# A change to a kernel

A Trainium2 kernel in Tile. Each change is traced through the code before it is run; then its result is given, and at the end why.

## The inputs

From the reference program:

~~~python
D_MODEL = 1024
BATCH = 1
SEQ = 512
DEPTH = 2
GRID_W = 64
CTX_LEN = 256
CONV_WIDTH = 512
CONV_TAPS = 3
HG_WIDTH = 512
HG_HEADS = 4
HG_HEAD_DIM = HG_WIDTH // HG_HEADS
MIX_WIDTH = CONV_WIDTH + HG_WIDTH
PROJ_WIDTH = 3 * CONV_WIDTH + 5 * HG_WIDTH
PROJ_SPLITS = (CONV_WIDTH, 2 * CONV_WIDTH, 3 * CONV_WIDTH, 3 * CONV_WIDTH + HG_WIDTH, 3 * CONV_WIDTH + 2 * HG_WIDTH, 3 * CONV_WIDTH + 3 * HG_WIDTH, 3 * CONV_WIDTH + 4 * HG_WIDTH)
CTX_STATE_LO = 3 * CONV_WIDTH + HG_WIDTH
CTX_STATE_HI = 3 * CONV_WIDTH + 4 * HG_WIDTH
CHUNK = 16
N_GROUPS = 4
EXPERTS_PER_GROUP = 8
N_EXPERTS = N_GROUPS * EXPERTS_PER_GROUP
TOP_K = 2
D_EXPERT = 512
ROUTE_BLOCK = 128
N_MOD = 6
NORM_EPS = 1e-6
kernel_name = 'hybrid_conv_hgrn2_hmoe_dit'
_first_inputs = setup_inputs
_narrow_inputs = setup_inputs
~~~

The reference program's inputs, by name, type and shape:

~~~text
x: float32 [1, 512, 1024]
c: float32 [1, 1024]
ctx: float32 [1, 256, 1024]
c_ctx: float32 [1024]
norm_w: float32 [2, 2, 1024]
w_ada: float32 [2, 1024, 6144]
b_ada: float32 [2, 6144]
w_in: float32 [2, 1024, 4096]
conv_w: float32 [2, 3, 512]
conv_norm_w: float32 [2, 512]
hg_lb: float32 [2, 2, 512]
hg_norm_w: float32 [2, 128]
w_out: float32 [2, 1024, 1024]
w_rg: float32 [2, 1024, 4]
b_rg: float32 [2, 4]
w_re: float32 [2, 1024, 32]
b_re: float32 [2, 32]
w_e_gu: float32 [2, 32, 1024, 1024]
w_e_down: float32 [2, 32, 512, 1024]
final_norm_w: float32 [1024]
~~~

## The kernel

This version passes the check below. Parts that the changes do not touch are left out, as marked.

~~~python
import math
from contextlib import ExitStack
import concourse.bass as bass
import concourse.tile as tile
from concourse import mybir
from concourse.bass import ds
from concourse._compat import with_exitstack
F32 = mybir.dt.float32
F32R = mybir.dt.float32r
I32 = mybir.dt.int32
BF = mybir.dt.bfloat16
AF = mybir.ActivationFunctionType
# ... lines 13 to 16 left out
D = 1024
# ... lines 18 to 26 left out
class Backbone:
# ... lines 28 to 91 left out
    def setup_router(self, consts, tmp):
# ... lines 93 to 101 left out
        self.eid = consts.tile([1, 32], I32, name="eid")
# ... lines 103 to 153 left out
        for l in range(2):
# ... lines 155 to 174 left out
            self.rankb.append(b)
# ... lines 176 to 180 left out
            st["ps"] = ps.tile([128, 512], F32, name="ada", bufs=1)
# ... lines 182 to 194 left out
            nc.tensor.matmul(st["ps"][32 * j:32 * j + 32, :], self.sT[:, k, :], w[:, 512 * j:512 * j + 512],
                             start=k == 0, stop=k == 7)
# ... lines 197 to 199 left out
        nc.vector.tensor_add(row, st["ps"], row)
# ... lines 201 to 217 left out
    def rstd(self, pool, ss, n, width, bufs=2):
# ... lines 219 to 285 left out
    def proj_T(self, W, H, ps, ctx=True):
# ... lines 287 to 295 left out
    def proj_N(self, W, H, i, ps, group=range(4)):
# ... lines 297 to 320 left out
    def head(self, l, hd, K2, Q2, Dk, q, Vn, SG, pool, hg, ps):
        nc = self.nc
        last = l == 1
        TQ = SEQ if last else TOK
        nb = TQ // 128
        A = hg.tile([128, 4, 512], F32, name="Al", bufs=1)
        Ac = None if last else hg.tile([128, 2, 256], F32, name="Ac", bufs=1)
# ... lines 328 to 365 left out
        Acv = None if last else Ac[:]
# ... lines 367 to 385 left out
        if not last:
            nc.scalar.copy(vw(Acv, 0, [[384, 2], [1, 128]]), PA[:, 1, :256].rearrange(n3, a=2))
        for r in range(4):
            rr = slice(32 * r, 32 * r + 32)
            nc.vector.tensor_copy(vw(A[rr], 32 * r, [[640, 4], [1, 32]]), red[rr, :4, :])
            if not last:
# ... lines 392 to 402 left out
        if not last:
# ... lines 404 to 427 left out
        for lat in ((True,) if last else (True, False)):
# ... lines 429 to 448 left out
    def conv(self, l, cb, H, YC, CS, wcol, pool, wp, ps):
        nc = self.nc
        last = l == 1
        T = SEQ if last else TOK
        t = YC[:, cb, :T]
        W = self.split_w(wcol(4 + cb), wp)
        for p, r in self.proj_T(W, H, ps, not last):
# ... lines 456 to 460 left out
        for p, r in self.proj_T(W, H, ps, not last):
# ... lines 462 to 474 left out
        if not last:
# ... lines 476 to 479 left out
        for p, r in self.proj_T(W, H, ps, not last):
# ... lines 481 to 498 left out
    def mixer(self, l, ps, st, ms):
        tc, nc, io = self.tc, self.nc, self.io
        last = l == 1
        nt = 4 if last else 6
        T = 128 * nt
        TQ = SEQ if last else TOK
        win = io["w_in"][l]
        def pool(name, side):
            return tc.tile_pool(name=f"{name}{l}", bufs=1, side=side, reuse_waits="tile")
        with pool("hy", "right") as hy, pool("wp", "right") as wp, pool("sg", "right") as sgp:
# ... lines 509 to 554 left out
            with pool("p1", "right") as p1:
                ada = [(0, g, k) for g in (1, 2) for k in range(8)] + [(1, g, k) for g in range(3) for k in range(8)]
                if last:
# ... lines 558 to 576 left out
                def hproj(hd):
# ... lines 578 to 587 left out
                    for p, t in self.proj_T(W, H, ps, not last):
# ... lines 589 to 610 left out
                if l == 0:
                    self.stp.__exit__(None, None, None)
                    xp = st.enter_context(tc.tile_pool(name="x", bufs=1, side="left", reuse_waits="tile"))
                    self.X = xp.tile([128, 6, D], F32, name="X")
                    self.setup_router(xp, p1)
# ... lines 616 to 620 left out
                self.pre = [self.load_expert(32 * l + self.static[l][0], self.ring())]
# ... lines 622 to 664 left out
    def proj_out(self, l, hy, sgp, SG, YC, CS, p2, wp, ps):
# ... lines 666 to 700 left out
        for g, h in ((0, 0), (0, 1), (1, 0)):
            if h == 1:
                W.append(wo(1, 0))
            elif g == 1:
                W.append(wo(1, 1))
# ... lines 706 to 710 left out
        w3 = hy.tile([128, 3, 2, D], F32, name="HA")
        w1 = hy.tile([128, 2, D], F32, name="YC")
        self.pre.append(self.load_chunks(32 * l + self.static[l][1], range(4), [w3[:, 0], w3[:, 1], w3[:, 2], w1]))
        hTs = [wp.tile([128, 8, 128], F32, name="raw", bufs=self.raw_bufs) for _ in range(2)]
        rows = {}
        for s, tiles in streams:
# ... lines 717 to 758 left out
        self.pre.append(self.load_chunks(32 * l + self.static[l][2], (0,), [w3[:, 2]]))
    def route(self, l, pool, ps):
# ... lines 761 to 769 left out
        def ts(o, a, s1, s2, o0, o1=None):
            if o1 is None:
# ... lines 772 to 833 left out
        stat = self.static[l]
        ns = len(stat)
        sl = slice(stat[0], stat[0] + ns)
# ... lines 837 to 892 left out
        slot, blk = pf[:, 1], pf[:, 0]
# ... lines 894 to 908 left out
        ts(self.eid, rk[:1, 64:96], float(32 * l), None, OP.add)
# ... lines 910 to 916 left out
        of = T([1], p=32)
# ... lines 918 to 927 left out
        pg = T([nt])
        nc.vector.reduce_sum(pg, eg.rearrange("p (a b) -> p a b", b=4), axis=AX)
        nc.vector.reciprocal(pg, pg)
# ... lines 931 to 934 left out
        tt(self.G[:, 0, :nt], pg, den, OP.mult)
# ... lines 936 to 1009 left out
    def load_chunks(self, e, which, tiles, q=None):
# ... lines 1011 to 1014 left out
        for c, w in zip(which, tiles):
            src, r = (wgu, 256 * c) if c < 4 else (wdn, 256 * (c - 4))
            o = (q or self.nc.sync).dma_start(w, src[i, r:r + 256, :].rearrange("a (k p) f -> p (a k) f", p=128))
            if q is not None:
                self.tc.keep_in_program_order(o)
        return list(tiles)
    def ring(self, n=6):
        out = []
        for _ in range(n):
            pool, name = self.slots.pop(0)
            self.slots.append((pool, name))
            out.append(pool.tile([128, 2, D], F32, name=name))
        return out
    def load_expert(self, e, tiles):
        return self.load_chunks(e, range(6), tiles)
    def scatter(self, yb, idx, rows):
# ... lines 1031 to 1034 left out
        for o in self.scats:
            self.tc.declare_no_dep(st.ins, o.ins, reason="each row is written by one block")
        self.scats.append(st)
# ... lines 1038 to 1041 left out
    def rows_in(self, kind, idx, xb, pool, ps):
# ... lines 1043 to 1047 left out
        xT = []
        for a in range(0, w // 128, 4):
# ... lines 1050 to 1053 left out
            t = pool.tile([128, 4, 128], F32, name="xT", bufs=self.xT_bufs)
            nc.vector.tensor_copy(t[:, :n].rearrange("p a b -> p (a b)"), pt[:, :128 * n])
            xT.append(t)
        q = w // 128
        return [xT[(k % q) // 4][:, k % q % 4, kind * (k // q):kind * (k // q) + kind] for k in range(8)]
    def gate_up(self, kind, xT, c, gu, pg):
        nc = self.nc
        f = 128 // kind
        for k in (2 * c, 2 * c + 1):
            st, sp = k == 0, k == 7
            if f == 1:
                for u in range(2):
                    nc.tensor.matmul(pg[u], xT[k], gu[:, k % 2, 512 * u:512 * u + 512], start=st, stop=sp)
            else:
                w = D // f
                for u in range(f):
                    nc.tensor.matmul(pg[kind * u:kind * u + kind, :w], xT[k], gu[:, k % 2, w * u:w * u + w],
                                     start=st, stop=sp)
    def activate(self, kind, pg, pool, ps):
        nc = self.nc
        hT = pool.tile([128, 4, 128], F32, name="hT", bufs=2)
        if kind == 128:
            h = pool.tile([128, 512], F32, name="au", bufs=2)
            nc.scalar.activation(h, pg[0], AF.Sigmoid)
            nc.vector.tensor_mul(h, pg[0], h)
            nc.vector.tensor_mul(h, pg[1], h)
# ... lines 1080 to 1087 left out
        nc.scalar.copy(au[:, :w], pg[:, :w])
# ... lines 1089 to 1099 left out
    def down(self, kind, hT, dn, idx, pool, ps, last=False):
# ... lines 1101 to 1103 left out
        if len(idx) == 2:
            return self.down_here(kind, hT, dn, idx, pool, ps, last)
# ... lines 1106 to 1121 left out
        ms = pool.tile([128, 512], F32, name="au", bufs=2)
        for u in range(f):
            scale(slice(kind * u, kind * u + kind), w, slice(w * u, w * u + w))
        yb = pool.tile([128, 512], F32, name="ys", bufs=4)
        py = ps.tile([128, 512], F32, name="acc", bufs=3)
        for k in range(4):
            for u in range(f):
                nc.tensor.matmul(py[kind * u:kind * u + kind, :w], hT[k], dn[k // 2][:, k % 2, w * u:w * u + w],
                                 start=k == 0, stop=k == 3)
        nc.vector.tensor_mul(yb[:, :w], py[:, :w], ms[:, :w])
        self.scatter(yb[:, :w], idx, self.yb.rearrange("t (f d) -> (t f) d", f=f))
    def down_here(self, kind, hT, dn, idx, pool, ps, last):
        nc = self.nc
        tok, gate = idx
        f = 128 // kind
        w = D // f
        grp = self.groups.setdefault(kind, [])
        e = len(grp)
        if not grp:
            self.YB.append(self.YB.pop(0))
            self.into[kind] = self.YB[-1]
        YB = self.into[kind]
        grp.append(tok)
        if len(grp) == f:
            self.tokens(kind, pool)
        if f == 1:
            for h in range(2):
                c = slice(512 * h, 512 * h + 512)
                py = ps.tile([128, 512], F32, name="acc", bufs=3)
                for k in range(4):
                    nc.tensor.matmul(py, hT[k], dn[k // 2][:, k % 2, c], start=k == 0, stop=k == 3)
                nc.vector.scalar_tensor_tensor(YB[:, c], py, gate, self.m5[:, c], op0=OP.mult, op1=OP.mult)
        else:
            py = ps.tile([128, 512], F32, name="acc", bufs=3)
            part = [(slice(kind * ((e - u) % f), kind * ((e - u) % f) + kind), slice(w * u, w * u + w)) for u in range(f)]
            for k in range(4):
                if k == 2 and last:
                    for _ in range(10):
                        nc.tensor.matmul(ps.tile([128, 512], F32, name="pS", bufs=2), self.onesb,
                                         self.onesb[:, 0:1].to_broadcast([128, 512]), start=True, stop=True)
                for pr, c in part:
                    nc.tensor.matmul(py[pr, :w], hT[k], dn[k // 2][:, k % 2, c], start=k == 0, stop=k == 3)
            for pr, c in part:
                nc.vector.scalar_tensor_tensor(YB[pr, c], py[pr, :w], gate[pr], self.m5[pr, c], op0=OP.mult, op1=OP.mult)
        if len(grp) == f:
            self.merge(kind, ps)
    def tokens(self, kind, pool):
        nc = self.nc
        f = 128 // kind
        grp = self.groups[kind]
        tk = pool.tile([128, 4], F32, name="tk", bufs=2)
        if len(grp) < f:
            nc.vector.memset(tk, 4096.0)
        for g in range(f):
            pr = slice(kind * g, kind * g + kind)
            for u in range(f):
                e = (u + g) % f
                if e < len(grp):
                    nc.vector.tensor_copy(tk[pr, u:u + 1], grp[e][pr])
        for i in range(4):
            for u in range(f):
                nc.vector.tensor_scalar(self.OT[:, u, 128 * i:128 * i + 128], self.io128, 128.0 * i, tk[:, u:u + 1],
                                        op0=OP.add, op1=OP.is_equal)
    def merge(self, kind, ps):
        nc = self.nc
        f = 128 // kind
        w = D // f
        YB = self.into[kind]
        del self.groups[kind]
        n = min(w, 512)
        for i in range(4):
            if i % 2:
                pa = [ps.tile([128, 512], F32, name="acc", bufs=3) for _ in range(2)]
            else:
                t = ps.tile([128, 2, 512], F32, name="pA", bufs=1)
                pa = [t[:, 0, :], t[:, 1, :]]
            for c in range(0, D, n):
                nc.tensor.matmul(pa[c // 512][:, c % 512:c % 512 + n], self.OT[:, c // w, 128 * i:128 * i + 128],
                                 YB[:, c:c + n], start=True, stop=True)
            for h in range(2):
# ... lines 1202 to 1207 stand in the diff
        for j, (kind, ri, wi) in enumerate(units):
            if kind < 128:
                pg.append(ps.tile([128, 512], F32, name="acc", bufs=3))
            elif j == 0:
                p = ps.tile([128, 2, 512], F32, name="pA", bufs=1)
# ... lines 1213 to 1229 stand in the diff
        ts.append(ts.pop(0))
        return ts[-1]
    def units(self, l, r):
        out, f, n, p = [], self.col0[l][r], self.rooms[l][r], self.pair0[l][r]
        while n:
            kind = 128 if n >= 128 else 64 if n >= 64 else 32
            t, c = {128: (self.idx128, p), 64: (self.idx64, f), 32: (self.idx32, f)}[kind]
            g = getattr(self, f"gt{kind}")[:, :, c:c + 1]
            wi = t[:, 1, c:c + 1] if kind < 128 else [t[:, 1 + h, c:c + 1] for h in range(2)]
            wi = (getattr(self, f"tk{kind}")[:, c:c + 1], g[:, 0]) if l else (wi, g[:, 0], g[:, 1])
            out.append((kind, t[:, 0, c:c + 1], wi))
            n, f, p = n - kind, f + kind // 64, p + kind // 128
        return out
    def moe(self, l, stat, xp, mp, ps, ms2):
        tc, nc, io = self.tc, self.nc, self.io
        if l:
            self.m5 = mp.tile([128, D], F32, name="m5")
            self.spread(self.m5r, self.m5, ps)
            for i in range(2):
                self.YB.append(mp.tile([128, D], F32, name=f"YB{i}"))
# ... lines 1250 to 1277 stand in the diff
            cm = mp.tile([128, 33], F32, name="cm")
            nc.vector.tensor_scalar(cm[:, :32], self.prefix[:, 1:33], self.pcol[:, :1], None, op0=OP.is_le)
            nc.vector.reduce_sum(cm[:, 32:33], cm[:, :32], axis=AX)
            tp = ps.tile([128, 512], F32, name="pS", bufs=2)
            nc.tensor.transpose(tp[:1, :128], cm[:, 32:33], self.ident)
            ei = mp.tile([1, NOV], I32, name="ei")
            nc.vector.tensor_scalar(ei, tp[:1, :NOV], float(32 * l), None, op0=OP.add)
            tab = [ps.tile([128, 512], F32, name="acc", bufs=3) for _ in range(3)]
            nb = float(self.ncols[l])
            io = self.io128[:, :64].unsqueeze(1).to_broadcast([128, 2, 64])
            for c in range(2):
                for i in range(nt):
                    o = mp.tile([128, 512], F32, name="au", bufs=2)
                    nc.vector.tensor_scalar(o[:, :128].rearrange("p (f b) -> p f b", f=2), io,
                                            self.pf[:, 1, c, i:i + 1], None, op0=OP.is_equal)
                    ob, oT = o[:, 256:256 + NOV], o[:, 384:384 + NOV]
                    nc.vector.tensor_scalar(ob, self.io128[:, :NOV], nb, self.pf[:, 0, c, i:i + 1], op0=OP.add,
                                            op1=OP.is_equal)
                    nc.vector.tensor_scalar(oT, ob, self.val[:, 0, i:i + 1], None, op0=OP.mult)
                    nc.vector.scalar_tensor_tensor(oT, ob, self.val[:, 1, i:i + 1], oT, op0=OP.mult, op1=OP.add)
                    nc.tensor.matmul(tab[0][:, :NOV], o[:, :128], oT, start=c + i == 0, stop=c == 1 and i == nt - 1)
                    nc.vector.tensor_scalar(oT, ob, self.G[:, c, i:i + 1], None, op0=OP.mult)
                    nc.tensor.matmul(tab[2][:, :NOV], o[:, :128], oT, start=c + i == 0, stop=c == 1 and i == nt - 1)
                    if c and not l:
                        nc.tensor.matmul(tab[1][:, :NOV], o[:, :128], ob, start=i == 0, stop=i == nt - 1)
            ti = mp.tile([128, 512], F32, name="au", bufs=2)
            c0, c1, c2, c3 = (ti[:, NOV * v:NOV * v + NOV] for v in range(4))
            if l:
                nc.vector.tensor_scalar(c1, tab[0][:, :NOV], 1024.0, None, op0=OP.add)
                nc.vector.tensor_copy(c2, tab[2][:, :NOV])
                nc.vector.memset(c3, 0.0)
            else:
                nc.vector.tensor_scalar(c3, tab[0][:, :NOV], 512.0 - 1024.0, None, op0=OP.is_ge)
                nc.vector.tensor_mul(c3, tab[2][:, :NOV], c3)
                nc.vector.tensor_sub(c2, tab[2][:, :NOV], c3)
                nc.vector.tensor_copy(c1, tab[1][:, :NOV])
                nc.vector.scalar_tensor_tensor(c1, tab[0][:, :NOV], 2.0, c1, op0=OP.mult, op1=OP.add)
                nc.vector.tensor_scalar(c1, c1, 2.0, self.off[64][:, 1:2], op0=OP.mult, op1=OP.add)
            nc.vector.tensor_scalar(c0, tab[0][:, :NOV], 2.0, self.off[64][:, 0:1], op0=OP.mult, op1=OP.add)
            tp = ps.tile([128, 512], F32, name="pS", bufs=2)
            for c in range(4):
                nc.tensor.transpose(tp[:NOV, 128 * c:128 * c + 128], ti[:, NOV * c:NOV * c + NOV], self.ident)
            tx = (mp.tile([128, 512], F32, name="au", bufs=2) if l else mp.tile([128, 512], F32, name="ys", bufs=4))[:NOV]
            nc.vector.tensor_copy(tx, tp[:NOV, :])
            nc.sync.dma_start(self.xidx, tx)
            ring = self.ring()
            with tc.For_i(0, vals[0], 1) as j:
                e = nc.sync.value_load(ei[0:1, ds(j, 1)], min_val=32 * l, max_val=32 * l + 31)
                w = self.load_expert(e, ring)
                xf = mp.tile([128, 4], F32, name="xf", bufs=1)
                with nc.allow_non_contiguous_dma(reason="one index per partition"):
                    nc.sync.dma_start(xf, self.xidx[ds(j, 1), :].rearrange("a (c p) -> p (a c)", p=128))
                ix = mp.tile([128, 2], I32, name="ix", bufs=1)
                nc.vector.tensor_copy(ix, xf[:, :2])
                self.scats = []
                wi = (xf[:, 1:2], xf[:, 2:3]) if l else (ix[:, 1:2], xf[:, 2:3], xf[:, 3:4])
                self.end(self.begin(w, [(64, ix[:, 0:1], wi)], xp, ps), mp, ps)
# ... lines 1335 to 1341 stand in the diff
        rows = self.ybs[l].rearrange("(t j) d -> t (j d)", j=2)[128 * i:128 * i + 128, :]
        n = 1 if i else 2
        for j in range(n):
            nc.sync.dma_start(y.rearrange("p a b -> p (a b)")[:, 2 * D // n * j:2 * D // n * (j + 1)],
                              rows[:, 2 * D // n * j:2 * D // n * (j + 1)])
        x = self.X[:, i, :]
        for j in range(2):
            nc.vector.tensor_add(x, x, y[:, j, :])
    def finish(self):
        tc, nc, io = self.tc, self.nc, self.io
        with tc.tile_pool(name="fin", bufs=1, side="right", reuse_waits="tile") as cp:
            fw = cp.tile([128, D], F32, name="fw")
            nc.sync.dma_start(fw, io["final_norm_w"].rearrange("(a d) -> a d", a=1).to_broadcast([128, D]))
            for i in range(4):
                x = self.X[:, i, :]
                o = cp.tile([128, D], F32, name="o", bufs=4)
                ss = cp.tile([128, 1], F32, name="ss", bufs=2)
                nc.scalar.activation(o, x, AF.Square, accum_out=ss)
                r = self.rstd(cp, ss, 1, D)
                nc.vector.scalar_tensor_tensor(o, x, r[:, :1], fw, op0=OP.mult, op1=OP.mult)
                nc.sync.dma_start(self.out[0, 128 * i:128 * i + 128, :], o)
    def pool(self, name, l, side):
        return self.tc.tile_pool(name=f"{name}{l}", bufs=1, side=side, reuse_waits="tile")
    def dbgout(self, l, **k):
        for n, t in k.items():
            if f"{n}{l}" in self.dbg:
                a = t[:]
                if a.dtype == F32R:
                    a = a.bitcast(F32)
                self.nc.sync.dma_start(self.dbg[f"{n}{l}"], a)
    rooms = [[320, 192, 128, 96, 96, 96] + [64] * 10 + [32] * 13 + [0] * 3,
             [160, 96, 96, 96] + [64] * 8 + [32] * 17 + [0] * 3]
    static = [[7, 8, 9], [7, 8, 9]]
    order = [[6, 16, 7, 17, 0, 18, 19, 1, 20, 21, 2, 22, 8, 3, 23, 9, 4, 24, 10, 5, 25, 11, 12, 26, 13, 14, 27, 15, 28],
             [4, 12, 5, 13, 0, 14, 15, 1, 16, 6, 17, 2, 18, 7, 19, 3, 20, 8, 21, 9, 22, 10, 23, 11, 24, 25, 26, 27, 28]]
    NOV = 28
    def plan(self):
        self.col0, self.pair0, self.ncols, self.split, self.pairs = [], [], [], [], []
        for rooms in self.rooms:
            f = p = 0
            col0, pair0, pairs, c64, c32 = [], [], [], [], []
            for n in rooms:
                col0.append(f)
                pair0.append(p)
                if n >= 128:
                    pairs.append((p, n // 128, f))
                c64 += range(f, f + n // 64)
                if n % 64:
                    c32.append(f + n // 64)
                f, p = f + -(-n // 64), p + n // 128
            self.col0.append(col0)
            self.pair0.append(pair0)
            self.ncols.append(f)
            self.split.append((max(c64) + 1, min(c32)))
            self.pairs.append(pairs)
    def run(self, stop=99):
        tc, nc = self.tc, self.nc
        self.plan()
        with ExitStack() as st:
            consts = st.enter_context(tc.tile_pool(name="consts", bufs=1, side="left"))
            ps = st.enter_context(tc.tile_pool(name="ps", bufs=1, space=PSUM))
            dram = st.enter_context(tc.tile_pool(name="dram", bufs=1, space=DRAM))
            self.modc = [[consts.tile([128, 8, 2], F32, name=f"mc{l}{m}") for m in range(2)] for l in range(2)]
            self.modA = [consts.tile([128, 8, 2], F32, name=f"mA{l}") for l in range(2)]
            self.stp = tc.tile_pool(name="st", bufs=1, side="left", reuse_waits="tile")
            stp = self.stp.__enter__()
            with tc.tile_pool(name="tmp", bufs=1, side="right", reuse_waits="tile") as tmp:
                self.setup(consts, tmp, ps, dram, stp)
            self.h2 = dram.tile([TOK, D], F32, name="h2")
            self.xidx = dram.tile([self.NOV, 512], F32, name="xidx")
            self.ybs = [dram.tile([256 * 6, D], F32, name="yb"), None]
            for l in range(2):
                with ExitStack() as ms:
                    self.mixer(l, ps, st, ms)
                    if stop == 4 * l:
                        return
                    with ExitStack() as rs:
                        r = []
                        for i, n in enumerate((3, 3, 2, 3)):
                            p = rs.enter_context(self.pool(f"r{i}", l, "right"))
                            r.append([(p, f"w{j}") for j in range(n)])
                        ms2 = tc.manual_schedule(engines={mybir.EngineType.SP})
                        ms2.__enter__()
                        r0, r1, r2, r3 = r
                        ra = self.slots
                        with self.pool("mx", l, "right") as xp:
                            self.scats = []
                            self.yb = self.ybs[l]
                            if l:
                                self.m5r = xp.tile([8, 128], F32, name="m5r")
# ... lines 1432 to 1434 left out
                            for n, k in (("64", nb), ("32", nb), ("128", 8), ("s", ns)):
                                setattr(self, "gt" + n, xp.tile([128, 2 - l, k], F32, name="gt" + n))
                                if l:
                                    setattr(self, "tk" + n, xp.tile([128, k], F32, name="tk" + n))
                            self.xbs = [[], [xp.tile([128, 512], F32, name=f"xb{i}") for i in range(3)]]
                            for t in self.xbs[1]:
                                nc.gpsimd.memset(t, 0.0)
                            with self.pool("rt", l, "right") as rp, self.pool("xq", l, "right") as xq:
                                e, chunk = 32 * l + self.static[l][2], [128, 2, D]
                                xw = xp.tile(chunk, F32, name="xw")
                                self.slots = list(r3)
                                if l:
                                    wl = self.ring(1) + [xq.tile(chunk, F32, name="xq"), self.X[:, 4:6, :], xw] + self.ring(1)
                                else:
                                    wl = self.ring(1) + [xq.tile(chunk, F32, name="xq"), xw] + self.ring(2)
# ... lines 1450 to 1457 left out
                                stat = []
                                for j, w in enumerate(self.pre):
# ... lines 1460 to 1462 left out
                                    stat.append(self.begin(w, [(32, self.idxs[:, 0, c], wi)], xp, ps))
# ... lines 1464 to 1470 left out
                                xw = xp.tile(chunk, F32, name="xw")
# ... lines 1472 to 1474 left out
                            self.dbgout(l, L=self.L, G=self.G, eid=self.eid, nov=self.nov)
                            if stop == 4 * l + 1:
                                return
                            with self.pool("moe", l, "right") as mp:
                                self.moe(l, stat, xp, mp, ps, ms2)
# ... lines 1480 to 1504 left out
~~~

## The check

Each version is built for the chip and then run in the instruction-level simulator with its race detector on. The run must end, and the outputs must be finite and agree with the reference within bounds. A version can fail by a data race, a semaphore race, a deadlock, NaN or inf, wrong values, a read of memory that it has not written, or a refusal by the build. The simulator fills memory that was never written with NaN and refuses most reads of bytes that still belong to an earlier tile. Tile gives a tile its slot at its first write; tiles of one tag take their slots in the order in which the code first writes them, while other ready work may be reordered; a deadlock over slots is found when the kernel is built.

## Change 1, to the kernel above

~~~diff
--- before.py
+++ after.py
@@ -1202,6 +1202,10 @@
                 x = self.X[:, i, 512 * h:512 * h + 512]
                 nc.vector.tensor_add(x, pa[h], x)
     def begin(self, w, units, xp, ps):
+        b, rest = self.start(w, units, xp, ps)
+        rest()
+        return b
+    def start(self, w, units, xp, ps):
         xT, pg = [], []
         for kind, ri, wi in units:
             xT.append(self.rows_in(kind, ri, self.rows_tile(kind), xp, ps))
@@ -1213,17 +1217,25 @@
                 pg.append([p[:, 0, :], p[:, 1, :]])
             else:
                 pg.append([ps.tile([128, 512], F32, name="acc", bufs=3) for _ in range(2)])
-        for c in range(4):
-            for j, u in enumerate(units):
-                self.gate_up(u[0], xT[j], c, w[c], pg[j])
-        return w, units, pg
-    def end(self, b, pool, ps, last=False):
+        def chunks(cs):
+            for c in cs:
+                for j, u in enumerate(units):
+                    self.gate_up(u[0], xT[j], c, w[c], pg[j])
+        chunks((0,))
+        return (w, units, pg), lambda: chunks((1, 2, 3))
+    def ahead(self, l, units):
+        if l:
+            return len(units) == 1 and units[0][0] < 128
+        return sum(1 if u[0] < 128 else 2 * (j > 0) for j, u in enumerate(units)) < 3
+    def end(self, b, pool, ps, last=False, between=None):
         w, units, pg = b
         act = lambda j: self.activate(units[j][0], pg[j], pool, ps)
         hT = [act(0)]
         for j, (kind, ri, wi) in enumerate(units):
             if j + 1 < len(units):
                 hT.append(act(j + 1))
+            elif between is not None:
+                between()
             self.down(kind, hT[j], w[4:], wi, pool, ps, last)
     def rows_tile(self, kind):
         ts = self.xbs[0 if kind == 128 else 1]
@@ -1250,28 +1262,45 @@
                 nc.gpsimd.memset(self.YB[-1], 0.0)
             self.OT = self.X[:, 4:6, :].rearrange("p a (b t) -> p (a b) t", b=2)
             self.groups, self.into = {}, {}
-        for b in stat:
-            self.end(b, mp, ps)
         left = [u[0] for r in self.order[l] for u in self.units(l, r)]
         def flush():
             for kind in list(self.groups):
                 if kind not in left:
                     self.tokens(kind, mp)
                     self.merge(kind, ps)
-        for n, r in enumerate(self.order[l]):
-            e = nc.sync.value_load(self.eid[0:1, r:r + 1], min_val=32 * l, max_val=32 * l + 31)
-            w = self.load_expert(e, self.ring())
-            if n == 28:
-                self.overflow(l, xp, mp, ps, ms2)
-            self.end(self.begin(w, self.units(l, r), xp, ps), mp, ps, n == 28)
-            if l:
-                for u in self.units(l, r):
+        order = self.order[l]
+        ws = {}
+        def load(n):
+            if n not in ws:
+                r = order[n]
+                e = nc.sync.value_load(self.eid[0:1, r:r + 1], min_val=32 * l, max_val=32 * l + 31)
+                ws[n] = self.load_expert(e, self.ring())
+        def begin(n):
+            load(n)
+            return self.start(ws[n], self.units(l, order[n]), xp, ps)
+        N = len(order)
+        for b in stat[:-1]:
+            self.end(b, mp, ps)
+        cur = stat[-1]
+        for n in range(-1, N):
+            nxt = []
+            fits = n + 1 < N - 1 and self.ahead(l, self.units(l, order[n + 1]))
+            self.end(cur, mp, ps, n == N - 1, (lambda: nxt.append(begin(n + 1))) if fits else None)
+            if l and n >= 0:
+                for u in self.units(l, order[n]):
                     left.remove(u[0])
                 flush()
+            if n + 1 == N - 1:
+                load(n + 1)
+                self.overflow(l, xp, mp, ps, ms2)
+            if n + 1 < N:
+                cur, rest = nxt[0] if nxt else begin(n + 1)
+                rest()
     def overflow(self, l, xp, mp, ps, ms2):
         tc, nc = self.tc, self.nc
         nt = 4 if l else 6
         NOV = self.NOV
+        scats = self.scats
         _, vals = nc.values_load_multi_w_load_instructions(self.nov[0:1, 0:1], min_val=0, max_val=NOV)
         ms2.__exit__(None, None, None)
         with tc.If(vals[0] > 0):
@@ -1335,7 +1364,7 @@
                 if l:
                     self.tokens(64, mp)
                     self.merge(64, ps)
-        self.scats = []
+        self.scats = scats
     def combine(self, l, i, cp):
         nc = self.nc
         y = cp.tile([128, 2, D], F32, name="y", bufs=3)
~~~

### Trace

1. The hunks in the diff's order.
- `begin` becomes `start` plus `rest()`. `start` touches the xb rows, `xT`, and the PSUM tags `pS` (2), `acc` (3) and `pA` (1, two banks), and it issues chunk 0 only. `rest` issues chunks 1 to 3.
- `ahead(l, units)` is a count of `acc` tiles.
- `end` gains `between`, called after the last `act` and before the last `down`.
- The `moe` loop runs n = -1..28. `load(n)` touches SP DMAs and the ring slots, `begin(n+1)` may run inside `end(cur)`, and expert 28 is loaded before `overflow`.
- `overflow` saves `self.scats` and restores it at its end in place of `[]`.

2. Python control flow. N = 29.
- n = -1: `cur = stat[-1]`, and `fits` tests 0 < 28. The lambda runs inside the same `end`, so its late-bound `n` and `nxt` are still this trip's. `last` is `-1 == 28`, false.
- n = 12: `begin(13)` runs inside `end` or after it, never both, by `nxt[0] if nxt else begin(n + 1)`.
- n = 27: `fits` tests 28 < 28, false. Then come `load(28)`, `overflow`, `begin(28)`, where `if n not in ws` skips a second load, and `rest()`.
- n = 28: `last` is true and nothing begins.

Each expert is begun, finished and ended once, in the old order. `left.remove` is guarded by `n >= 0`, and `flush` still comes after each dynamic expert.

3. `acc` in layer 0. Could `down` lack a buffer while the next `pg` is held? All `act` calls of `cur` precede `between`, so `cur`'s banks can be released.
- r=6 (64) holds 1 for the next.
- r=0 (320: 128, 128, 64) counts 0+2+1 = 3 and is refused.
- r=1 (192: 128, 64) holds `pA` and 1 `acc`.
- r=2 (128) holds `pA` only.
- r=3,4,5 (64, 32) hold 2, with predecessors 8, 9, 10 of kind 64, whose `down` takes one `acc`. The total is 3.

The branch for kind 128 in `down` is partly left out. The only begun-ahead successor of a last unit of kind 128 is r=22 after r=2. It holds one `acc` and no `pA`, which leaves two `acc` and `pA`.

4. `acc` and `pA` in layer 1. `ahead` admits one unit below 128, hence one `acc` and no `pA`. `down_here` takes `py` (1), released by `scalar_tensor_tensor`. `merge` at i = 0 takes `pA`, and at i = 1 it takes two `acc` at once: 1 + 2 = 3. At i = 3 the pair waits for the adds of i = 1, which depend on nothing later. A `flush` merge before `rest()` has the same count. No cycle.

5. The static experts. Three begun statics hold three `acc`. `end(stat0)` activates, freeing one, and `down` uses it. `end(stat1)` is alike. At `end(stat[-1])` in layer 0 all the others are gone, so order[0] (r=6, kind 64) takes one and `down` takes one.

6. Slot order. `start` writes chunk 0 of every `pg` before `down` first writes `py`. Had two units been left unwritten, `py` would precede them in the tag; `chunks((0,))` loops over all units, so it does not.

7. Accumulation across the interleaving. The next expert's groups stay open while `down` starts others. By the Trainium skill's PSUM page, a first matmul clears bits over its own 2 KiB bank and the quadrants written. `py`, `pA`, `pS` and `pg` are separate live tiles in separate banks. Within one `pg`, kinds 32 and 64 start at multiples of 32, so the groups sit in distinct quadrants. `rest()` uses k = 2..7 with `st` false and adds to kept sums. VectorE evacuates `py`, not the open bank.

8. Weight ring. Could `load(n+1)` need a slot that `down(cur)` still reads? The pools give 3+3+2+3 = 11 slots. If expert n takes 0..5, its `w[4:]` is in 4, 5 and the next takes 6..10, 0. Slot 0 held gate chunk 0, consumed by `rest()` before `end(cur)`. Expert n+2 takes 1..6, loaded after `down(n)`. No cycle for the dynamic experts, with at least 8 slots needed.

9. The ring at n = -1. The last static's down chunks sit in tiles of `wl`: its last two entries if chunks 1..5 go in order, so two `r3` slots in layer 0, and `xw` and one `r3` slot in layer 1. SP is manually ordered, so a first ring that included those slots would deadlock: SP would wait on a `down` whose PE work follows gate chunks fed by that same load. The lines that reset `self.slots` after the statics are left out. With r3 behind r0, r1, r2 the first six are free of it; the printed lines show no contrary order.

10. The second `xw` tile. Its use is left out, and `xbs[0]` starts empty, so it may serve kind-128 rows. In layer 1 its first write needs the old `xw` released by `down(stat[-1])`. Order[0] there is r=4, kind 64, using `xbs[1]`, so its gather does not depend on the new tile. Pool is not in `engines={mybir.EngineType.SP}`, so other ready Pool work may pass a waiting first write. No forced cycle.

11. SBUF tags. `xT` of the next expert is allocated after `cur`'s `rest()`, which finished with the old ones, so the peak is unchanged. `hT` has two buffers: the activations of `cur` all precede `between`, and the next activation comes in the next `end`. `xbs[1]` has three tiles, and write-after-read is tracked. `au`, `ys` and `tk` are not taken by the printed parts of `start`. New operands: none.

12. `OT` overlays `X[:, 4:6, :]`, which held a weight chunk of the last static in layer 1. It is followed by `xw` and a ring tile in `wl`, so it is a gate chunk under the order of step 9, read in the static `begin`. `tokens` writes it later, and `start` never touches it.

13. `self.scats = scats`. Could expert 28's scatter be unordered against the overflow's? Inside the loop `self.scats = []` builds a different list, so the restored list holds only scatters from before the If. `declare_no_dep` then frees scatter 28 from those alone, and its dependence on the overflow scatters stays. The freed pairs write disjoint rows, by "each row is written by one block". The reads in `combine` still depend on the writers of `yb`; the same list already handles many undeclared writers. Layer 1 goes through `down_here` and scatters nothing.

14. Overflow's PSUM. `tab` takes all three `acc`. Because `fits` is false at n = 27, no `pg` is open there; only expert 28's weights are in flight, as before. The `ring()` inside takes the next six slots, as in the old order.

15. Weighing. No printed line gives a certain fault. The riskiest new access is the next expert's `pg` held across `down` and `merge`, closed by `< 3` and by `len(units) == 1 and units[0][0] < 128`. What remains is a slot deadlock at n = -1, through the unprinted slot order, and less so the restored scatter list. The forecast is a pass.

Verdict before the run: it passes the check (chance of passing: 80 in 100).

### Result

The version passed the check. It also gave the right result on a Trainium2 chip.

## Why change 1 passed

A near version deadlocked:

~~~text
DeadlockException: Deadlock detected!
Tile w3_8625 (needed by I-8492, BassTileConditionalBlock from kernel.py::1305) is waiting for a slot of tag 'w3' (without tag= or offset=, a tile's tag is its name) of pool 'ra0' (bufs=1); all of that tag's slots are held by w3_8444.
If the tiles on a line above must be live at the same time, raise bufs= for their tag or give some of them another tag.
  line 1529, in kernel: with _tile.TileContext(nc) as tc:
~~~

From that version to this one:

~~~diff
--- before.py
+++ after.py
@@ -1224,6 +1224,8 @@
         chunks((0,))
         return (w, units, pg), lambda: chunks((1, 2, 3))
-    def banks(self, units):
-        return sum(1 if u[0] < 128 else 2 * (j > 0) for j, u in enumerate(units))
+    def ahead(self, l, units):
+        if l:
+            return len(units) == 1 and units[0][0] < 128
+        return sum(1 if u[0] < 128 else 2 * (j > 0) for j, u in enumerate(units)) < 3
     def end(self, b, pool, ps, last=False, between=None):
         w, units, pg = b
@@ -1283,5 +1285,5 @@
         for n in range(-1, N):
             nxt = []
-            fits = n + 1 < N and n + 1 != N - 2 and self.banks(self.units(l, order[n + 1])) < 3
+            fits = n + 1 < N - 1 and self.ahead(l, self.units(l, order[n + 1]))
             self.end(cur, mp, ps, n == N - 1, (lambda: nxt.append(begin(n + 1))) if fits else None)
             if l and n >= 0:
@@ -1289,7 +1291,6 @@
                     left.remove(u[0])
                 flush()
-            if n + 1 == N - 2:
-                load(N - 2)
-                load(N - 1)
+            if n + 1 == N - 1:
+                load(n + 1)
                 self.overflow(l, xp, mp, ps, ms2)
             if n + 1 < N:
~~~

The easiest place to break is the weight ring around `overflow`. Its `ring = self.ring()` takes six tiles inside the `tc.If` block, while any expert already loaded but not yet begun keeps its own six until matmuls that follow the block.

The passing version keeps this small: `if n + 1 == N - 1:` comes after expert 27 has ended, and only `load(n + 1)` runs. At most 6 + 6 = 12 tiles must be live together, as in the original order.

The near version ran `load(N - 2)` and `load(N - 1)` before `overflow`, so 6 + 6 + 6 = 18 were needed. The message shows a conditional block needing a `w3` tile of pool `ra0` whose slot is held by `w3_8444`. The holder is likely a weight of expert 27: its readers come after the block, and the block waits for its slot. The original and this version fit 12 and the near one does not fit 18, so the ring likely has 12 to 17 slots. The rule that a held slot blocks the block comes from the message; the counts come from the code.

The banks are the second risk. In layer 1 `ahead` admits one unit below 128, so one held `acc` plus the two of `merge` make three. The near `banks` rule would have admitted kinds 64 and 32, making four. The message is for layer 0, so whether that would deadlock is not shown by a run.

The trace in hindsight. The forecast was right, but the ring was closed on a wrong count.

Step 8: "The pools give 3+3+2+3 = 11 slots" is false for the ring in use. Those pools name only `w0` to `w2`, and the message shows a slot `w3` in `ra0`. Eleven could not hold the 12 tiles of expert 28 and `overflow`. Its slot numbers fall with it. "at least 8 slots needed" is also unsupported: chunk 0 of the next expert needs only one slot outside the two of `w[4:]`. Gate chunk 0 is consumed by `chunks((0,))` in `start`, not by `rest()` as the step says.

Step 14 is true yet never adds 6 + 6, the sum that decides.

Steps 3 to 5 recount correctly and close the bank risk, apart from the kind-128 branch of `down` and the static experts in layer 1. Step 1 calls `ahead` a count of `acc` tiles; it returns a truth value, and in layer 1 it tests for a single unit below 128. Step 9 overstates its deadlock: only chunk 0 of the next expert is read before `down(stat[-1])`, so only a first slot among those of its down chunks would close the cycle, not any of the six. Steps 9, 10 and 12 rested on left-out lines; the pass settles the deadlock doubts at n = -1 and the check's view of `scats`.

To carry over. When weight loads are hoisted ahead of a conditional block that takes its own ring tiles, add the tiles still awaiting readers after the block to those the block takes, and compare with what the passing order already needs. When a begun expert is held across `merge`, count `acc` and `pA` the same way.
